# A change to a kernel

A Trainium2 kernel in raw Bass. Each change is traced through the code before it is run; then its result is given, and at the end why.

## The inputs

From the reference program:

~~~python
D_MODEL = 1024
BATCH = 1
SEQ = 512
DEPTH = 1
CHUNK = 64
HEAD_DIM = 64
D_A = 384
HEADS_A = D_A // HEAD_DIM
D_B = 256
HEADS_B = D_B // HEAD_DIM
D_C = 384
HEADS_C = D_C // HEAD_DIM
D_MIX = D_A + D_B + D_C
IN_COLS = 2 * D_A + 3 * D_B + 2 * D_C
CONV_A_WIDTH = 31
CONV_B_WIDTH = 3
SG_BLOCK = 128
PEER_HEADS = 8
D_KEY = 256
N_KEYS = 128
N_EXPERTS = N_KEYS * N_KEYS
TOPK = 16
PEER_BLOCK = 128
PLE_DIM = 256
EPS = 1e-6
DEPTH_2 = 2
N_A_LAYERS = DEPTH_2 // 2
N_B_LAYERS = DEPTH_2 - N_A_LAYERS
SSM_DIM = D_MODEL
SSM_GROUP_DIM = 16
SSM_GROUPS = SSM_DIM // SSM_GROUP_DIM
SSM_STATE = 64
SSM_CHUNK = 128
N_HEADS = 8
Q_BLOCK = 128
REL_BUCKETS = 32
REL_MAX_EXACT = REL_BUCKETS // 2
REL_MAX_DIST = 128
D_FF = 2816
CONV_WIDTH = 3
NEG_INF = -1e30
_drawn_inputs = setup_inputs
def setup_inputs(seed=0):
    out = dict(first_inputs(seed))
    for name, value in second_inputs(seed + 1).items():
        if name != "x":
            out[name + "_2"] = value
    return out
def setup_inputs(seed=0):
    import zlib
    import numpy as np
    out = dict(_drawn_inputs(seed))
    spreads = {}
    factors = {'ln_a_b': 5.007,
     'ln_c_g': 4.753,
     'ln_c_b': 8.0,
     'g_ffn': 5.452,
     'g_ple': 6.415,
     'ssm_norm_2': 5.335,
     'ssm_lambda_re_2': 64.0,
     'k_norm_2': 9.032,
     'attn_norm_2': 2.739,
     'lambda_k1_2': 4.478,
     'lambda_k2_2': 5.076,
     'ple_norm_2': 5.181,
     'subln_2': 3.206,
     'ffn_conv_b_2': 3.332}
    for name, (base, spread) in spreads.items():
        noise = np.random.default_rng([zlib.crc32(name.encode()), seed]).standard_normal(out[name].shape)
        drawn = base * np.exp(spread * noise) if base else spread * noise
        out[name] = __import__('jax').numpy.asarray(drawn.astype(out[name].dtype))
    for name, factor in factors.items():
        out[name] = (out[name] * factor).astype(out[name].dtype)
    return out
~~~

## The kernel

This version passes the check below. Parts that the changes do not touch are left out, as marked.

~~~python
import math
from contextlib import ExitStack
import numpy as np
import concourse.bass as bass
from concourse import mybir
F32 = mybir.dt.float32
F16, BF16 = mybir.dt.float16, mybir.dt.bfloat16
U32 = mybir.dt.uint32
ALU = mybir.AluOpType
ACT = mybir.ActivationFunctionType
AX = mybir.AxisListType.X
P = 128
SEQ, D = 512, 1024
KT = D // P
# ... lines 15 to 21 left out
HEADS, TOPK, NKEYS = 8, 16, 128
# ... lines 23 to 25 left out
CH = 8
NCH = SEQ // CH
# ... lines 28 to 46 left out
NSLOT = NBANK = 4
NSPLIT = 2
# ... lines 49 to 51 left out
STAGES = ["setup", "mixer", "w_out", "w_q", "peer", "ple_a", "final_a", "ssm_in", "ssm", "glu",
          "up0", "down0", "ple0", "kv", "attn", "attn_o", "up1", "down1", "ple1"]
LAYER_STAGE = {"w_in": "mixer", "w_k": "kv", "w_v": "kv", "attn_q": "kv"}
def build(nc, A, first=0, last=99):
    stages = [s for i, s in enumerate(STAGES) if i == 0 or first <= i <= last]
    SLAB0, TILE0, SLABS, KTILES, TILES = {}, {}, {}, {}, {}
# ... lines 58 to 60 left out
        if LAYER_STAGE.get(name, name) in stages:
# ... lines 62 to 64 left out
    def used(s):
        return s - FIRST + 1
    def full(s):
        return s // NSLOT + (1 if s % NSLOT >= FIRST % NSLOT and FIRST < NSLOT else 0)
    NORM = {}
# ... lines 70 to 72 left out
    PLES = [name for name in ("ple_a", "ple0", "ple1") if name in stages]
    ctx = ExitStack()
    with ctx:
        def sb(name, shape, dt=F32):
            return ctx.enter_context(nc.sbuf_tensor(name, shape, dt))
        def sem(name):
            return ctx.enter_context(nc.semaphore(name))
        hT = sb("hT", [P, KT, SEQ])
        aT = sb("aT", [P, KT, SEQ])
# ... lines 82 to 84 left out
        sq = sb("sq", [P, 2, SEQ])
# ... lines 86 to 89 left out
        blk64 = consts[:, 2 * P:3 * P]
# ... lines 91 to 93 left out
        eps = sb("eps", [P, 1])
        ones_row = sb("ones_row", [1, P])
        idx = sb("idx", [P, 2, TOPK], U32)
        Z = sb("Z", [P, FT * SEQ])
        R = sb("R", [P, 22528])
        banks = [ctx.enter_context(nc.psum_tensor(f"bank{i}", [P, SEQ], F32)) for i in range(8)]
# ... lines 100 to 114 left out
        xs = parts_of(R, 14848, KT, SEQ)
        wsp = parts_of(R, 18944, NSPLIT, WSLOT)
        def col(name, i=0, n=1):
            return cols[:, COLS[name] + i:COLS[name] + i + n]
# ... lines 119 to 123 left out
        stage_done = sem("stage_done")
        loaded = sem("loaded")
        w_full = [sem(f"w_full{i}") for i in range(NSLOT)]
        w_used = sem("w_used")
        mm_done = sem("mm_done")
        evac_done = sem("evac_done")
        sumsq = sq[:, 0, :]
        ss_ready, stat_mm = sem("ss_ready"), sem("stat_mm")
        rs_ready, a_ready = sem("rs_ready"), sem("a_ready")
        setup_ready = sem("setup_ready")
        out_stored = sem("out_stored")
# ... lines 135 to 146 left out
        vld, in_mm, in_ev = sem("vld"), sem("in_mm"), sem("in_ev")
        y_val, conv_ready = sem("y_val"), sem("conv_ready")
        m_ready, gm_mm, gm_used, g_c, g_sq, g_rs, g_out = [sem(n) for n in
            ("m_ready", "gm_mm", "gm_used", "g_c", "g_sq", "g_rs", "g_out")]
        v_mm, v_ev, v_act, v_norm, mix_mm, mix_used = [sem(n) for n in
# ... lines 152 to 181 left out
        keys_loaded = sem("keys_loaded")
        u_full = [sem(f"u_full{i}") for i in range(RING)]
        v_full = [sem(f"v_full{i}") for i in range(RING)]
        u_used, v_used = sem("u_used"), sem("v_used")
        q_cur, sc_mm, sc_used, top_done, ex_done, dots_done, gelu_done, actg_done, diag_done, out_used, idx_ready = [
            sem(n) for n in ("q_cur", "sc_mm", "sc_used", "top_done", "ex_done", "dots_done", "gelu_done",
                             "actg_done", "diag_done", "out_used", "idx_ready")]
        nt_mm, nt_ev, back_mm, back_used = sem("nt_mm"), sem("nt_ev"), sem("back_mm"), sem("back_used")
# ... lines 190 to 193 left out
        p_loaded, sg_ready, p_split = sem("p_loaded"), sem("sg_ready"), sem("p_split")
        split_done, x_split = sem("split_done"), sem("x_split")
        SPLITS = [name for name in ("w_out", "glu", "attn_o") if name in stages]
        beat, beats = sb("beat", [P, 3]), sem("beats")
        uperm = view(Z, 0, KT, SEQ)
# ... lines 199 to 226 left out
        [ssm_loaded, u_stored, u_back, powers_ready, g_ready, e_ready, h_mm, h_ev, bt_mm, t_mm, bt_ev, te_ev, s_v_mm, vs_ready, vp_mm,
         yv_ready, yp_mm, x_ready, y_mm, yo_ev, y_stored, y_back, y_total, ph_ready, tab_ready, prep] = [
            sem(n) for n in ("ssm_loaded", "u_stored", "u_back", "powers_ready", "g_ready", "e_ready", "h_mm", "h_ev", "bt_mm", "t_mm",
# ... lines 230 to 233 left out
        c_ready, g_conv, g_act, prod_done = [sem(n) for n in ("c_ready", "g_conv", "g_act", "prod_done")]
        KQ = view(Z, 0, 2 * HEADS, SEQ)
        vt = view(R, 0, NT, D)
        a2s = parts_of(R, 4096, KT, SEQ)
        vf = view(R, 8192, KT, SEQ)
        gs, gi = rstd, xt
# ... lines 240 to 249 left out
        ss = view(R, 5120, 2, SEQ)
        ee = view(R, 6144, 2, 2, SEQ)
        att = view(R, 8192, 2, SEQ)
        attT = view(R, 9216, 2, NT, P)
# ... lines 254 to 262 stand in the diff
        GATED = [name for name in ("ple_a", "glu", "ple0", "ple1") if name in stages]
        FFNS = [name for name in ("up0", "up1") if name in stages]
        TURN = 1.0 / (2.0 * math.pi)
        ROUND = 1.5 * 2.0 ** 23
        PI_HI, PI_LO = 6.28125, 2.0 * math.pi - 6.28125
        PI_MAX = 3.1415925
        block = ctx.enter_context(nc.Block())
# ... lines 270 to 276 stand in the diff
        @block.sync
        def _(sp):
            def stream(name):
                s0, n = SLAB0[name], SLABS[name]
                k = KTILES[name] * P
                W = A[name]
                straight = n if s0 % NSLOT or n % NSLOT else NSLOT if s0 - NSLOT < FIRST else 0
                for i in range(straight):
                    s = s0 + i
                    if s - NSLOT >= FIRST:
                        sp.wait_ge(split_done, used(s - NSLOT))
                    sp.dma_start(wring[:, s % NSLOT, 0:k], W[i]).then_inc(w_full[s % NSLOT], 16)
                if straight == n:
                    return
                with sp.Fori(0, (n - straight) // NSLOT) as r:
                    for u in range(NSLOT):
                        sp.wait_ge(split_done, r * NSLOT + used(s0 + straight + u - NSLOT))
                        sp.dma_start(wring[:, u, 0:k], W[r * NSLOT + (straight + u)]).then_inc(w_full[u], 16)
# ... lines 295 to 297 left out
            if stage("mixer"):
# ... lines 299 to 302 left out
            if stage("w_out"):
                stream("w_out")
            if stage("w_q"):
                sp.wait_ge(stage_done, after("mixer"))
                sp.dma_start(keysT, A["keysT"]).then_inc(keys_loaded, 16)
                sp.dma_start(iota16, A["iota16"]).then_inc(keys_loaded, 16)
                stream("w_q")
            def flat(t, n):
                return t.ap()[n].rearrange("a b -> (a b)")
            for name in stages:
                before = stages[stages.index(name) - 1]
# ... lines 314 to 320 stand in the diff
                    sp.wait_ge(stage_done, after(before))
                    sp.dma_start(sbc, A["ssm_bc"]).then_inc(ssm_loaded, 16)
                    sp.dma_start(spar, A["ssm_par"]).then_inc(ssm_loaded, 16)
                    sp.dma_start(kpow, A["ssm_k"]).then_inc(ssm_loaded, 16)
                    sp.dma_start(jnum, A["ssm_j"]).then_inc(ssm_loaded, 16)
                    stream(name)
                    for n in range(KT):
                        sp.wait_ge(evac_done, used(TILE0[name] + n))
                        sp.dma_start(flat(uD, n).rearrange("(s p j) -> p s j", p=P, j=NCH),
                                     uperm[:, n, :].rearrange("p (s j) -> p s j", j=NCH)).then_inc(u_stored, 16)
# ... lines 331 to 333 left out
                if name == "ssm":
                    for n in range(KT):
# ... lines 336 to 338 left out
                        sp.dma_start(uall[:, n, :].rearrange("p (s j) -> p s j", j=NCH),
                                     flat(yD, n).rearrange("(s p j) -> p s j", p=P, j=NCH)).then_inc(y_back, 16)
                if name == "kv":
                    stream("w_k")
                    sp.wait_ge(stage_done, after(before))
                    sp.dma_start(relb[0:BUCKETS, :].rearrange("b (h p) -> b h p", p=P), A["relb"])\
                      .then_inc(kv_loaded, 16)
                    sp.dma_start(onehot, A["onehot"]).then_inc(kv_loaded, 16)
                    sp.dma_start(lamv, A["lam"]).then_inc(kv_loaded, 16)
                    stream("w_v")
                    stream("attn_q")
                    sp.wait_ge(b_ev, HEADS)
                    sp.dma_start(biasD.ap().rearrange("p (h m) -> p h m", m=SKEW), bias_sb).then_inc(b_stored, 16)
# ... lines 352 to 358 stand in the diff
        def _(pe):
            def norm_stats(i):
                pe.wait_ge(ss_ready, i + 1)
                pe.matmul(banks[5][:, :], onesD, sumsq, start=True, stop=True).then_inc(stat_mm, 1)
            def free_bank(t, r, step):
                if step or t - NBANK >= FIRST:
                    pe.wait_ge(evac_done, r * step + used(t - NBANK))
            PARTS = ((0, 0), (0, 1), (1, 0))
            def product(bank, slot, k0, n, x, ready=None, base=0, start=True, stop=True, first_of_slab=True):
                for k in range(n):
                    if ready is not None:
                        pe.wait_ge(ready, base + k + 1)
                    for p, (i, j) in enumerate(PARTS):
                        w, v = wsp[:, slot, i, (k0 + k) * P:(k0 + k + 1) * P], x[:, k, j, :]
                        mm = pe.matmul(bank[:, :], low(w) if i else w, low(v) if j else v,
                                       start=(start and k == 0 and p == 0), stop=(stop and k == n - 1 and p == 2))
                        if k == 0 and p == 0 and first_of_slab:
                            mm.then_inc(w_used, 1)
                return mm
            def plain(name, x, ready=None, base=0):
                n, s0, t0, kt = SLABS[name], SLAB0[name], TILE0[name], KTILES[name]
                if s0 % NSLOT or n % NSLOT:
                    for i in range(n):
                        s, t = s0 + i, t0 + i
                        pe.wait_ge(split_done, used(s))
                        free_bank(t, 0, 0)
                        product(banks[t % NBANK], s % NSPLIT, 0, kt, x, ready if i == 0 else None, base)\
                            .then_inc(mm_done, 1)
                    return
                with pe.Fori(0, n // NSLOT) as r:
                    for u in range(NSLOT):
                        pe.wait_ge(split_done, r * NSLOT + used(s0 + u))
                        free_bank(t0 + u, r, NSLOT)
                        product(banks[u], u % NSPLIT, 0, kt, x, ready if u == 0 else None, base).then_inc(mm_done, 1)
            def paired(name, x, ready, base):
                n, s0, t0 = SLABS[name], SLAB0[name], TILE0[name]
                with pe.Fori(0, n // NSLOT) as r:
                    for u in range(NSLOT):
                        pe.wait_ge(split_done, r * NSLOT + used(s0 + u))
                        free_bank(t0 + 2 * u, r, 2 * NSLOT)
# ... lines 399 to 404 stand in the diff
                n, s0, t0, kt = SLABS[name], SLAB0[name], TILE0[name], KTILES[name]
                with pe.Fori(0, n // (2 * NSLOT)) as r:
                    for u in range(NBANK):
                        free_bank(t0 + u, r, NBANK)
                        for half in range(2):
                            v = 2 * u + half
                            pe.wait_ge(split_done, r * (2 * NSLOT) + used(s0 + v))
                            mm = product(banks[u], v % NSPLIT, 0, kt, x[:, half * kt:(half + 1) * kt, :, :],
                                         start=(half == 0), stop=(half == 1))
                        mm.then_inc(mm_done, 1)
            pe.wait_ge(loaded, 48)
            barrier(pe, "setup")
            if stage("mixer"):
                norm_stats(NORM["mixer"])
                plain("w_in", xs, a_ready, KT * NORM["mixer"])
                pe.wait_ge(evac_done, used(TILE0["w_in"] + 17))
# ... lines 421 to 428 left out
                for i in range(TA):
                    if i:
                        pe.wait_ge(g_c, i)
                    pe.matmul(banks[4][:, :], blk64, ca[:, i, :], start=True, stop=True).then_inc(gm_mm, 1)
                    pe.wait_ge(g_sq, i + 1)
                    pe.matmul(banks[5][:, :], blk64, sq[:, i % 2, :], start=True, stop=True).then_inc(gm_mm, 1)
# ... lines 435 to 447 left out
                barrier(pe, "mixer")
            if stage("w_out"):
                plain("w_out", xs, x_split, KT * SPLITS.index("w_out"))
                barrier(pe, "w_out")
            if stage("w_q"):
# ... lines 453 to 462 left out
                barrier(pe, "w_q")
            if stage("peer"):
# ... lines 465 to 490 left out
                with pe.Fori(0, UNITS // 2 - 2) as i:
# ... lines 492 to 501 left out
                    for T in range(NT):
                        mm = pe.transpose(banks[6 + k % 2][:, T * P:(T + 1) * P], acc[:, T, k * P:(k + 1) * P], ident)
                    mm.then_inc(back_mm, 1)
# ... lines 505 to 511 stand in the diff
                if stage(f"up{i}"):
                    norm_stats(NORM[f"up{i}"])
                    plain(f"up{i}", xs, a_ready, KT * NORM[f"up{i}"])
                    barrier(pe, f"up{i}")
# ... lines 516 to 526 stand in the diff
                norm_stats(NORM["final_a"])
                barrier(pe, "final_a")
            if stage("ssm_in"):
                norm_stats(NORM["ssm_in"])
                plain("ssm_in", xs, a_ready, KT * NORM["ssm_in"])
                barrier(pe, "ssm_in")
            if stage("ssm"):
# ... lines 534 to 559 left out
                def recur(n, par, last=False):
# ... lines 561 to 583 left out
                    for g in range(GT):
                        out = banks[7][:, g * NCH:(g + 1) * NCH]
                        pe.matmul(out, Tg[:, par, g, :], uall[:, n, g * NCH:(g + 1) * NCH], start=True, stop=False)
                        mm = pe.matmul(out, row(emat[:, par, g, :, :]),
                                       xpad[:, g, 0:NCH], start=False, stop=True)
# ... lines 589 to 594 left out
                with pe.Fori(0, KT // 2 - 2) as i:
# ... lines 596 to 599 left out
                barrier(pe, "ssm")
            if stage("glu"):
                plain("glu", xs, x_split, KT * SPLITS.index("glu"))
                barrier(pe, "glu")
            feed_forward(0)
            if stage("ple0"):
                ple("ple0")
# ... lines 607 to 613 stand in the diff
                        b = 2 * T + c
                        if b >= 2:
                            pe.wait_ge(v2_ev, b - 1)
                        for k in range(4):
# ... lines 618 to 625 stand in the diff
                    if h >= 2:
                        pe.wait_ge(b_ev, h - 1)
                    pe.matmul(banks[h % 2][:, 0:SKEW], relb[:, h * P:(h + 1) * P], onehot,
                              start=True, stop=True).then_inc(b_mm, 1)
                barrier(pe, "kv")
            if stage("attn"):
# ... lines 632 to 676 left out
                barrier(pe, "attn")
            if stage("attn_o"):
                plain("attn_o", xs, x_split, KT * SPLITS.index("attn_o"))
                barrier(pe, "attn_o")
# ... lines 681 to 684 left out
        def _(ac):
            def norm_root(i):
                ac.wait_ge(stat_mm, i + 1)
                ac.activation(rstd[:, 1, :], banks[5][:, :], ACT.Sqrt, bias=eps[:, :]).then_inc(rs_ready, 1)
            def copies(name, out):
                t0, n = TILE0[name], TILES[name]
                with ac.Fori(0, n // NBANK) as r:
                    for u in range(NBANK):
                        ac.wait_ge(mm_done, r * NBANK + used(t0 + u))
                        ac.activation(out[:, r * NBANK + u, :], banks[u][:, :], ACT.Copy).then_inc(evac_done, 1)
            ac.wait_ge(loaded, 48)
            barrier(ac, "setup")
            if stage("mixer"):
                norm_root(NORM["mixer"])
                for i in range(TILES["w_in"]):
                    t = TILE0["w_in"] + i
                    ac.wait_ge(mm_done, used(t))
                    ac.activation(zt[:, i, :], banks[t % NBANK][:, :],
                                  ACT.Sigmoid if TA <= i < 2 * TA else ACT.Copy).then_inc(evac_done, 1)
                for T in range(NT):
                    ac.wait_ge(v_mm, T + 1)
                    ac.activation(vtok[:, T, :], banks[6 + T % 2][:, 0:D_C], ACT.Copy).then_inc(v_ev, 1)
                for i in range(TA):
# ... lines 708 to 710 left out
                    ac.activation(sq[:, i % 2, :], ca[:, i, :], ACT.Square).then_inc(g_sq, 1)
# ... lines 712 to 714 left out
                    ac.activation(rstd[:, 1, :], banks[5][:, :], ACT.Sqrt, bias=eps[:, :]).then_inc(g_rs, 1)
# ... lines 716 to 721 left out
                barrier(ac, "mixer")
            if stage("w_out"):
                barrier(ac, "w_out")
            if stage("w_q"):
# ... lines 726 to 732 left out
                barrier(ac, "w_q")
            if stage("peer"):
# ... lines 735 to 743 left out
                def weights(n, par):
                    ac.wait_ge(dots_done, n + 1)
                    ac.activation(gel[:, par, :], act[:, par, :], ACT.Gelu_apprx_tanh).then_inc(gelu_done, 1)
# ... lines 747 to 771 left out
                barrier(ac, "peer")
            def sigmoids(name, gate):
                t0 = TILE0[name]
                for n in range(KT):
                    t = t0 + 2 * n + gate
                    ac.wait_ge(mm_done, used(t))
                    if n >= 2:
                        ac.wait_ge(evac_done, used(t0 + 2 * n - 3))
# ... lines 780 to 785 left out
            def feed_forward(i):
                if stage(f"up{i}"):
                    norm_root(NORM[f"up{i}"])
                    t0, base = TILE0[f"up{i}"], FT * FFNS.index(f"up{i}")
                    w2, b = COLS[f"ffn_w{i}"] + 2, COLS[f"ffn_b{i}"]
                    def pair(u, r=None):
                        for gv in range(2):
                            f = u if r is None else r * 2 + (u + 2)
                            ac.wait_ge(mm_done, f * 2 + used(t0 + gv))
                            if r is not None or base:
                                ac.wait_ge(prod_done, f + base - 1)
                            at = f * 2 + gv
                            ac.activation(conv[:, u, gv, :], banks[(2 * u + gv) % NBANK][:, :], ACT.Identity,
                                          bias=cols[:, bass.ds(at + b, 1)], scale=cols[:, bass.ds(at * 3 + w2, 1)])\
                              .then_inc(c_ready, 1)
                        ac.wait_ge(g_conv, f + (base + 1))
                        ac.activation(conv[:, u, 0, :], conv[:, u, 0, :], ACT.Gelu_apprx_tanh).then_inc(g_act, 1)
                    pair(0)
                    pair(1)
                    with ac.Fori(0, FT // 2 - 1) as r:
                        pair(0, r)
                        pair(1, r)
# ... lines 808 to 822 stand in the diff
                norm_root(NORM["final_a"])
                barrier(ac, "final_a")
            if stage("ssm_in"):
                norm_root(NORM["ssm_in"])
                ac.wait_ge(ssm_loaded, 64)
                ac.activation(small[:, 0, :], spar[:, 2, :], ACT.Exp).then_inc(prep, 1)
                for n in range(KT):
                    if n == NBANK:
# ... lines 831 to 835 left out
                        ac.activation(AR, AR, ACT.Sin, bias=halfpi[:, :], scale=-1.0)
                        ac.drain().then_inc(prep, 1)
                    t = TILE0["ssm_in"] + n
                    ac.wait_ge(mm_done, used(t))
                    ac.activation(uperm[:, n, :].rearrange("p (s j) -> p j s", j=NCH),
                                  banks[t % NBANK][:, :].rearrange("p (j s) -> p j s", s=CH), ACT.Copy)\
                      .then_inc(evac_done, 1)
                barrier(ac, "ssm_in")
            if stage("ssm"):
# ... lines 845 to 853 left out
                def input_matrices(n, par):
# ... lines 855 to 861 left out
                    ac.activation(hmat, banks[2][:, 0:P], ACT.Copy).then_inc(h_ev, 1)
                def output_matrices(n, par):
                    if not (isinstance(n, int) and n < 2):
                        ac.wait_ge(y_mm, n - 1)
                    for half in range(2):
                        ac.wait_ge(t_mm, n * 2 + (half + 1))
                        ac.activation(Tg[:, par, :, half * SEQ // 8:(half + 1) * SEQ // 8]
                                      .rearrange("p g (t c) -> p t g c", c=GC),
                                      banks[3 + 3 * half][:, :].rearrange("p (t g c) -> p t g c", g=GT, c=GC),
                                      ACT.Copy).then_inc(te_ev, 1)
                def recur(n, par, last=False):
# ... lines 873 to 875 left out
                    ac.activation(vs, banks[4][:, :], ACT.Copy).then_inc(vs_ready, 1)
# ... lines 877 to 883 left out
                    ac.activation(ysb[:, par, :], banks[7][:, :], ACT.Copy).then_inc(yo_ev, 1)
# ... lines 885 to 889 left out
                with ac.Fori(0, KT // 2 - 2) as i:
                    for par in range(2):
                        recur(i * 2 + (par + 2), par)
                recur(KT - 2, 0)
                recur(KT - 1, 1, True)
                for n in range(KT):
                    ac.wait_ge(y_total, n + 1)
                    ac.activation(aT[:, n, :].rearrange("p (j s) -> p j s", s=CH),
                                  uperm[:, n, :].rearrange("p (s j) -> p j s", j=NCH), ACT.Gelu_apprx_tanh)
                barrier(ac, "ssm")
            if stage("glu"):
                sigmoids("glu", 1)
                barrier(ac, "glu")
            feed_forward(0)
            if stage("ple0"):
                ple("ple0")
# ... lines 906 to 922 stand in the diff
                    ac.wait_ge(b_mm, h + 1)
                    ac.activation(bias_sb[:, h, :], banks[h % 2][:, 0:SKEW], ACT.Copy).then_inc(b_ev, 1)
                barrier(ac, "kv")
            if stage("attn"):
                def queries(h):
                    ac.activation(qh, KQ[:, h + HEADS, :], ACT.Copy)
                    ac.activation(kh, KQ[:, h, :], ACT.Copy)
                    ac.drain().then_inc(qh_ready, 1)
                def head_values(h):
                    ac.activation(vh, vt[:, :, bass.ds(h * P, P)], ACT.Copy).then_inc(vh_ready, 1)
                def exps(h, qt):
                    w = (qt + 1) * P
                    for c in range(2):
                        ac.wait_ge(mx_ready, h * 8 + (2 * qt + c + 1))
                        ac.activation(ee[:, qt % 2, c, 0:w], ss[:, c, 0:w], ACT.Exp, bias=nm[:, c, :],
# ... lines 938 to 942 left out
                def head(h, last=False):
# ... lines 944 to 954 left out
                    ac.activation(aT[:, h, :], banks[6][:, :], ACT.Copy).then_inc(o_ev, 1)
# ... lines 956 to 970 left out
                barrier(ac, "attn")
            if stage("attn_o"):
                barrier(ac, "attn_o")
# ... lines 974 to 977 left out
        def _(ve):
            def split_tile(dst, src):
                ve.drain()
                ve.tensor_copy(dst[:, 0, :], src)
                ve.drain()
                return ve.tensor_tensor(low(dst[:, 1, :]), src, dst[:, 0, :], ALU.subtract)
# ... lines 984 to 991 left out
            def squares_done(then):
                if then in NORM:
# ... lines 994 to 999 left out
            def norm_scale(i):
                ve.wait_ge(rs_ready, i + 1)
                ve.reciprocal(rstd[:, 0, :], rstd[:, 1, :])
                ve.drain()
            def norm_tiles(gains, parts, ready, out=None):
                for k in range(KT):
                    t = xt[:, k % 2, :] if out is None else out[:, k, :]
                    ve.scalar_tensor_tensor(t, hT[:, k, :], col(gains, k), rstd[:, 0, :], ALU.mult, ALU.mult)
                    split_tile(parts[:, k, :, :], t).then_inc(ready, 1)
# ... lines 1009 to 1016 stand in the diff
                squares_from_here(then)
                with ve.Fori(0, n // NBANK) as r:
                    for u in range(NBANK):
                        ve.wait_ge(mm_done, r * NBANK + used(t0 + u))
                        h = hT[:, r * NBANK + u, :]
                        ve.tensor_tensor(h, h, banks[u][:, :], ALU.add).then_inc(evac_done, 1)
                        if then in NORM:
                            add_square(h)
                squares_done(then)
            ve.memset(eps[:, :], EPS)
            ve.memset(ones_row[:, :], 1.0)
            ve.wait_ge(loaded, 48)
            if len(stages) > 1 and stages[1] in NORM:
                all_squares(stages[1])
            barrier(ve, "setup")
            if stage("mixer"):
                norm_apply(NORM["mixer"], "g_mix")
                ve.memset(ypad[:, :, 0:CONV_A - 1], 0.0)
                ve.memset(mpad[:, :, 0:CONV_B - 1], 0.0)
                ve.wait_ge(evac_done, used(TILE0["w_in"] + 2 * TA - 1))
# ... lines 1037 to 1050 left out
                ve.wait_ge(evac_done, used(TILE0["w_in"] + 11))
# ... lines 1052 to 1099 left out
                barrier(ve, "mixer")
            if stage("w_out"):
                split_input(y)
                residual("w_out", "w_q")
                barrier(ve, "w_out")
            if stage("w_q"):
                norm_apply(NORM["w_q"], "g_ffn", aT)
                barrier(ve, "w_q")
            if stage("peer"):
# ... lines 1109 to 1193 left out
                for k in range(KT):
                    ve.wait_ge(back_mm, k + 1)
                    ve.tensor_tensor(hT[:, k, :], hT[:, k, :], banks[6 + k % 2][:, :], ALU.add).then_inc(back_used, 1)
                    if "ple_a" in NORM:
                        add_square(hT[:, k, :])
                squares_done("ple_a")
                barrier(ve, "peer")
            def gated(name, gate, then):
                squares_from_here(then)
                t0, base = TILE0[name], KT * GATED.index(name)
                for n in range(KT):
                    t = t0 + 2 * n
                    ve.wait_ge(mm_done, used(t + 1))
                    ve.wait_ge(sg_ready, base + n + 1)
                    ve.tensor_tensor(pe_in[:, n % 2, :], sg[:, n % 2, :], banks[(t + 1 - gate) % NBANK][:, :],
                                     ALU.mult).then_inc(evac_done, 2)
                    ve.drain()
                    ve.tensor_tensor(hT[:, n, :], hT[:, n, :], pe_in[:, n % 2, :], ALU.add)
                    if then in NORM:
# ... lines 1213 to 1223 stand in the diff
                if stage(f"up{i}"):
                    norm_apply(NORM[f"up{i}"], f"ffn_norm{i}")
                    base = FT * FFNS.index(f"up{i}")
                    w0 = COLS[f"ffn_w{i}"]
                    with ve.Fori(0, FT // 2) as r:
                        for u in range(2):
                            for gv in range(2):
                                buf, bank = conv[:, u, gv, :], banks[(2 * u + gv) % NBANK]
# ... lines 1232 to 1236 left out
                                ve.scalar_tensor_tensor(buf[:, 2:], bank[:, 0:SEQ - 2], cols[:, bass.ds(at, 1)],
                                                        buf[:, 2:], ALU.mult, ALU.add).then_inc(evac_done, 1)
# ... lines 1239 to 1242 left out
                            ve.tensor_tensor(xt[:, u, :], conv[:, u, 0, :], conv[:, u, 1, :],
                                             ALU.mult).then_inc(prod_done, 1)
                            split_tile(ffz[:, r * 2 + u, :, :], xt[:, u, :])
                    barrier(ve, f"up{i}")
# ... lines 1247 to 1257 stand in the diff
                ve.tensor_scalar(n, n, ROUND, None, ALU.subtract)
                ve.drain()
                ve.scalar_tensor_tensor(x, n, -PI_HI, x, ALU.mult, ALU.add)
                ve.drain()
# ... lines 1262 to 1267 left out
            if stage("final_a"):
                norm_scale(NORM["final_a"])
                for k in range(KT):
                    ve.scalar_tensor_tensor(hT[:, k, :], hT[:, k, :], col("g_final", k), rstd[:, 0, :],
                                            ALU.mult, ALU.mult).then_inc(a_ready, 1)
                all_squares("ssm_in")
# ... lines 1274 to 1276 left out
            if stage("ssm_in"):
# ... lines 1278 to 1334 left out
                barrier(ve, "ssm_in")
            if stage("ssm"):
# ... lines 1337 to 1346 left out
                def recur(n, par, last=False):
# ... lines 1348 to 1365 left out
                    ve.tensor_tensor(xpad[:, :, 1:], t1.rearrange("p (g j) -> p g j", j=NCH),
                                     t2.rearrange("p (g j) -> p g j", j=NCH), ALU.subtract)
# ... lines 1368 to 1373 left out
                with ve.Fori(0, KT // 2 - 2) as i:
                    for par in range(2):
                        recur(i * 2 + (par + 2), par)
                recur(KT - 2, 0)
                recur(KT - 1, 1, True)
                ve.wait_ge(y_back, 16 * KT)
# ... lines 1380 to 1388 stand in the diff
            if stage("ple0"):
                ple("ple0", "ple_norm0", "kv")
            if stage("kv"):
                norm_apply(NORM["kv"], "kv_norm")
                norm_tiles("attn_norm", a2s, a2_ready)
                ve.wait_ge(kv_loaded, 48)
                ve.memset(relb[BUCKETS:BUCKETS + 1, :], NEG)
                ve.tensor_tensor(lamt[:, :, :], lamv[:, 0:4:2, :], lamv[:, 1:4:2, :], ALU.mult)
                ve.tensor_scalar(sub1[:, :], col("subln"), 1.0 - LAM_INIT, None, ALU.mult)
# ... lines 1398 to 1405 stand in the diff
                barrier(ve, "kv")
            if stage("attn"):
                ve.wait_ge(b_back, 16)
                ve.drain().then_inc(sc_free, NBANK)
# ... lines 1410 to 1453 left out
                head(0)
                with ve.Fori(0, HEADS - 2) as i:
                    head(i + 1)
# ... lines 1457 to 1465 stand in the diff
            if stage("ple1"):
                ple("ple1", "ple_norm1", None)
        @block.gpsimd
        def _(po):
            def tick():
                po.tensor_tensor(beat[:, 0:1], beat[:, 1:2], beat[:, 1:2], ALU.add)
                po.drain()
            def split(name):
                s0, n, w = SLAB0[name], SLABS[name], KTILES[name] * P
                def slab(s, r=0):
                    src, slot = wring[:, s % NSLOT, 0:w], s % NSPLIT
                    po.wait_ge(w_full[s % NSLOT], r * 16 + 16 * full(s))
                    if not (isinstance(r, int) and s - NSPLIT < FIRST):
                        po.wait_ge(w_used, r * NSLOT + used(s - NSPLIT + 1))
                    po.tensor_tensor(wsp[:, slot, 0, 0:w], src, one.broadcast_to([P, w]), ALU.mult)
                    po.drain()
                    po.tensor_tensor(low(wsp[:, slot, 1, 0:w]), src, wsp[:, slot, 0, 0:w], ALU.subtract)
                    po.drain().then_inc(split_done, 1)
                straight = n if s0 % NSLOT or n % NSLOT else NSLOT if s0 - NSPLIT < FIRST else 0
                for i in range(straight):
                    slab(s0 + i)
                if straight < n:
                    with po.Fori(0, (n - straight) // NSLOT) as r:
                        for u in range(NSLOT):
                            slab(s0 + straight + u, r)
            one = beat[:, 2:3]
# ... lines 1492 to 1507 stand in the diff
                    for k in range(TOPK):
                        slot = k % RING
                        if k % 4 == 0 and not (i is None and n == 0 and k < RING):
                            if i is not None:
                                po.wait_ge(beats, i * (2 * BEATS) + (par * BEATS + at + k // 4 + 1))
                            po.wait_ge(used_up, n * TOPK + (k - RING + 4))
                            if i is not None:
                                po.tensor_tensor(beat[:, 0:1], beat[:, 1:2], beat[:, 1:2], ALU.add)\
                                  .then_inc(beats, 1)
                        po.indirect_dma_start(ring[:, slot, :], None, table,
                                              bass.IndirectOffsetOnAxis(idx[:, par, k:k + 1], 0))\
                          .then_inc(arrived[slot], 16)
                def unit(n, par, i=None):
                    po.wait_ge(idx_ready, n + 1)
                    gather(uring, A["expert_u"], u_full, u_used, n, par, i, 0)
                    gather(vring, A["expert_v"], v_full, v_used, n, par, i, BEATS // 2)
                po.tensor_tensor(beat[:, 0:1], beat[:, 1:2], beat[:, 1:2], ALU.add).then_inc(beats, 1)
                unit(0, 0)
                unit(1, 1)
                with po.Fori(0, UNITS // 2 - 1) as i:
# ... lines 1528 to 1534 stand in the diff
                def matrices(n, par):
                    grp = bass.ds(n * GT, GT)
                    for dst, a1, b1, a2, b2, i0, op, used_up, count, ready in (
                            (gmat, AR, bb, AIs, bbp, 0, ALU.add, h_mm, n - 1, g_ready),
                            (emat, AR, Cm, AI, D2, CH, ALU.subtract, y_mm, n - 1, e_ready)):
                        if not isinstance(n, int):
                            po.wait_ge(used_up, count)
                            tick()
                        dst = dst[:, par, :, :, :]
                        po.tensor_tensor(dst, a1[:, grp, i0:i0 + CH].unsqueeze(3).broadcast_to([P, GT, CH, GC]),
                                         b1[:, grp, :].unsqueeze(2).broadcast_to([P, GT, CH, GC]), ALU.mult)
                        po.tensor_tensor(gtmp, a2[:, grp, i0:i0 + CH].unsqueeze(3).broadcast_to([P, GT, CH, GC]),
                                         b2[:, grp, :].unsqueeze(2).broadcast_to([P, GT, CH, GC]), ALU.mult)
                        po.drain()
                        po.tensor_tensor(dst, dst, gtmp, op)
                        po.drain().then_inc(ready, 1)
                if name in ("ple_a", "ssm_in", "glu", "up0", "down0", "ple0", "attn_o", "up1", "down1", "ple1"):
                    split(name)
                if name == "kv":
                    for layer in ("w_k", "w_v", "attn_q"):
                        split(layer)
                if name == "ssm_in":
                    po.wait_ge(powers_ready, 1)
                    matrices(0, 0)
                    matrices(1, 1)
                if name == "ssm":
# ... lines 1561 to 1567 stand in the diff
              "iota16": (P, TOPK), "expert_u": (NKEYS * NKEYS, D), "expert_v": (NKEYS * NKEYS, D)}
    for name, n, k, _ in LAYERS:
        shapes[name] = (n, P, k * P)
    for name in ("ple_a", "ple0", "ple1"):
        shapes["p_" + name] = (P, 2, SEQ)
    shapes.update({"ssm_par": (P, 3, GROUPS), "ssm_bc": (P, 4, GROUPS, GC),
                   "ssm_k": (P, 2 * CH), "ssm_j": (P, NCH), "lam": (P, 4, HD), "relb": (BUCKETS, HEADS, P),
# ... lines 1575 to 1583 left out
def _lay_out(inputs):
# ... lines 1585 to 1607 left out
    for i in range(2):
        out[f"ple{i}"] = gated(g["ple_w_gate_2"][i], g["ple_w_proj_2"][i])
        out[f"p_ple{i}"] = tiles(g["p_2"][i, 0].T)
        up = slabs(g["ffn_w_up_2"][i])
# ... lines 1612 to 1620 left out
    glu = slabs(permuted(g["ssm_w_glu_2"][0], 0))
# ... lines 1622 to 1678 left out
~~~

## The check

Each version is built for the chip and then run in the instruction-level simulator with its race detector on. The run must end, and the outputs must be finite and agree with the reference within bounds. A version can fail by a data race, a semaphore race, a deadlock, NaN or inf, wrong values, a read of memory that it has not written, or a refusal by the build. The simulator fills memory that was never written with NaN and refuses most reads of bytes that still belong to an earlier tile.

## Change 1, to the kernel above

~~~diff
--- before.py
+++ after.py
@@ -254,9 +254,9 @@
         nm = view(R, 10240, 2, 1)
         sm = view(R, 10242, 2, 2)
         rr = view(R, 10246, 2, 1)
-        [kv_loaded, a2_ready, v2_mm, v2_ev, gq_ready, gq_mm, gq_sqrt, gq_out, lam_ready, lam_exp, b_mm, b_ev, b_stored,
+        [kv_loaded, a2_ready, v2_mm, v2_ev, gq_ready, gq_free, x_gelu, gq_mm, gq_sqrt, gq_out, lam_ready, lam_exp, b_mm, b_ev, b_stored,
          b_back, at_sc, rel_ready, sc_free, mx_ready, exp_done, cb_done, tr_mm, tr_ev, pv_mm, o_ev, qh_ready, vh_ready] = [
-            sem(n) for n in ("kv_loaded", "a2_ready", "v2_mm", "v2_ev", "gq_ready", "gq_mm", "gq_sqrt", "gq_out",
+            sem(n) for n in ("kv_loaded", "a2_ready", "v2_mm", "v2_ev", "gq_ready", "gq_free", "x_gelu", "gq_mm", "gq_sqrt", "gq_out",
                              "lam_ready", "lam_exp", "b_mm", "b_ev", "b_stored", "b_back", "at_sc", "rel_ready", "sc_free",
                              "mx_ready", "exp_done", "cb_done", "tr_mm", "tr_ev", "pv_mm", "o_ev", "qh_ready",
                              "vh_ready")]
@@ -270,7 +270,7 @@
         def stage(name):
             return name in stages
         def after(name):
-            return 4 * len([s for s in stages if STAGES.index(s) <= STAGES.index(name)])
+            return 3 * len([s for s in stages if STAGES.index(s) <= STAGES.index(name)])
         def barrier(eng, name):
             eng.drain().then_inc(stage_done, 1)
             eng.wait_ge(stage_done, after(name))
@@ -314,7 +314,8 @@
                 if name in ("glu", "up0", "down0", "attn_o", "up1", "down1"):
                     stream(name)
                 if name in PLES:
-                    sp.wait_ge(stage_done, after(before))
+                    up = {"ple0": "up0", "ple1": "up1"}.get(name, before)
+                    sp.wait_ge(stage_done, after(up))
                     sp.dma_start(pT, A["p_" + name]).then_inc(p_loaded, 16)
                     stream(name)
                 if name == "ssm_in":
@@ -352,7 +353,7 @@
                     sp.wait_ge(b_stored, 16)
                     sp.dma_start(near_bias, bass.AP(biasD, P - 1, [[HEADS * SKEW - 1, P], [SKEW, HEADS], [1, 2 * P]]))\
                       .then_inc(b_back, 16)
-            sp.wait_ge(stage_done, 4 * len(stages))
+            sp.wait_ge(stage_done, 3 * len(stages))
             sp.dma_start(A["outT"], hT[:, :, :]).then_inc(out_stored, 16)
             sp.wait_ge(out_stored, 16)
         @block.tensor
@@ -399,6 +400,8 @@
                         product(banks[2 * u % NBANK], u % NSPLIT, 0, KT, x, ready if u == 0 else None, base)\
                             .then_inc(mm_done, 1)
                         free_bank(t0 + 2 * u + 1, r, 2 * NSLOT)
+                        if u == 0:
+                            pe.wait_ge(p_split, PLES.index(name) + 1)
                         product(banks[(2 * u + 1) % NBANK], u % NSPLIT, KT, 2, ps, first_of_slab=False)\
                             .then_inc(mm_done, 1)
             def halves(name, x):
@@ -505,7 +508,6 @@
                 barrier(pe, "peer")
             def ple(name):
                 norm_stats(NORM[name])
-                pe.wait_ge(p_split, PLES.index(name) + 1)
                 paired(name, xs, a_ready, KT * NORM[name])
                 barrier(pe, name)
             def feed_forward(i):
@@ -516,11 +518,11 @@
                 if stage(f"down{i}"):
                     halves(f"down{i}", ffz)
                     barrier(pe, f"down{i}")
-            def group_stat(m, mean):
+            def group_stat(m, mean, u=None):
+                b = (m if u is None else u) % 2
                 pe.wait_ge(gq_ready, m + 1)
-                if m >= 2:
-                    pe.wait_ge(gq_sqrt, m - 1)
-                pe.matmul(banks[4 + m % 2][:, :], mean, sq[:, m % 2, :], start=True, stop=True).then_inc(gq_mm, 1)
+                pe.wait_ge(gq_free, m + 1)
+                pe.matmul(banks[4 + b][:, :], mean, sq[:, b, :], start=True, stop=True).then_inc(gq_mm, 1)
             if stage("ple_a"):
                 ple("ple_a")
             if stage("final_a"):
@@ -607,7 +609,12 @@
             if stage("kv"):
                 norm_stats(NORM["kv"])
                 plain("w_k", xs, a_ready, KT * NORM["kv"])
-                plain("w_v", xs)
+                with pe.Fori(0, SLABS["w_v"] // NSLOT) as r:
+                    for u in range(NSLOT):
+                        pe.wait_ge(split_done, r * NSLOT + used(SLAB0["w_v"] + u))
+                        free_bank(TILE0["w_v"] + u, r, NSLOT)
+                        product(banks[u], u % NSPLIT, 0, KT, xs).then_inc(mm_done, 1)
+                        group_stat(r * NSLOT + u, blk64, u)
                 plain("attn_q", a2s, a2_ready, 0)
                 for T in range(NT):
                     for c in range(2):
@@ -618,8 +625,7 @@
                             mm = pe.transpose(banks[6 + c][:, k * P:(k + 1) * P], vf[:, 4 * c + k, T * P:(T + 1) * P],
                                               ident)
                         mm.then_inc(v2_mm, 1)
-                        group_stat(2 * b, blk64)
-                        group_stat(2 * b + 1, blk64)
+                        group_stat(HEADS + b, blk64)
                 pe.wait_ge(kv_loaded, 48)
                 pe.wait_ge(rel_ready, 1)
                 for h in range(HEADS):
@@ -808,15 +814,13 @@
                     barrier(ac, f"up{i}")
                 if stage(f"down{i}"):
                     barrier(ac, f"down{i}")
-            def group_square(m, x):
-                if m >= 2:
-                    ac.wait_ge(gq_mm, m - 1)
-                ac.activation(sq[:, m % 2, :], x, ACT.Square).then_inc(gq_ready, 1)
-            def group_sqrt(m):
+            def group_square(m, x, u=None):
+                ac.wait_ge(gq_free, m + 1)
+                ac.activation(sq[:, (m if u is None else u) % 2, :], x, ACT.Square).then_inc(gq_ready, 1)
+            def group_sqrt(m, u=None):
+                b = (m if u is None else u) % 2
                 ac.wait_ge(gq_mm, m + 1)
-                if m >= 2:
-                    ac.wait_ge(gq_out, m - 1)
-                ac.activation(gs[:, m % 2, :], banks[4 + m % 2][:, :], ACT.Sqrt, bias=eps[:, :]).then_inc(gq_sqrt, 1)
+                ac.activation(gs[:, b, :], banks[4 + b][:, :], ACT.Sqrt, bias=eps[:, :]).then_inc(gq_sqrt, 1)
             if stage("ple_a"):
                 ple("ple_a")
             if stage("final_a"):
@@ -906,17 +910,22 @@
             if stage("kv"):
                 norm_root(NORM["kv"])
                 copies("w_k", KQ[:, 0:HEADS, :])
-                copies("w_v", vf)
+                ac.drain()
+                with ac.Fori(0, HEADS // NBANK) as r:
+                    for u in range(NBANK):
+                        m = r * NBANK + u
+                        group_square(m, KQ[:, m, :], u)
+                        ac.wait_ge(mm_done, r * NBANK + used(TILE0["w_v"] + u))
+                        ac.activation(vf[:, m, :], banks[u][:, :], ACT.Copy).then_inc(evac_done, 1)
+                        group_sqrt(m, u)
                 copies("attn_q", KQ[:, HEADS:, :])
                 ac.drain()
                 for b in range(2 * NT):
-                    group_square(2 * b, KQ[:, 2 * b, :])
-                    group_square(2 * b + 1, KQ[:, 2 * b + 1, :])
+                    group_square(HEADS + b, KQ[:, HEADS + b, :])
                     ac.wait_ge(v2_mm, b + 1)
                     ac.activation(vt[:, b // 2, (b % 2) * SEQ:(b % 2 + 1) * SEQ], banks[6 + b % 2][:, :], ACT.Copy)\
                       .then_inc(v2_ev, 1)
-                    group_sqrt(2 * b)
-                    group_sqrt(2 * b + 1)
+                    group_sqrt(HEADS + b)
                 ac.wait_ge(lam_ready, 1)
                 ac.activation(lams[:, 2:4, :], lams[:, 0:2, :], ACT.Exp).then_inc(lam_exp, 1)
                 for h in range(HEADS):
@@ -1009,8 +1018,10 @@
             def norm_apply(i, gains, out=None):
                 norm_scale(i)
                 norm_tiles(gains, xs, a_ready, out)
-            def split_input(src):
+            def split_input(src, ready=None):
                 for k in range(KT):
+                    if ready is not None:
+                        ve.wait_ge(ready, k + 1)
                     split_tile(xs[:, k, :, :], src[:, k, :]).then_inc(x_split, 1)
             def residual(name, then):
                 t0, n = TILE0[name], TILES[name]
@@ -1213,11 +1224,11 @@
                         add_square(hT[:, n, :])
                 squares_done(then)
             def ple(name, gains, then):
-                norm_apply(NORM[name], gains)
                 ve.wait_ge(p_loaded, 16 * (PLES.index(name) + 1))
                 split_tile(ps[:, 0, :, :], pT[:, 0, :])
                 split_tile(ps[:, 1, :, :], pT[:, 1, :])
                 ve.drain().then_inc(p_split, 1)
+                norm_apply(NORM[name], gains)
                 gated(name, 0, then)
                 barrier(ve, name)
             def feed_forward(i):
@@ -1247,11 +1258,13 @@
                 if stage(f"down{i}"):
                     residual(f"down{i}", f"ple{i}")
                     barrier(ve, f"down{i}")
-            def group_scale(m, x, gain):
+            def group_scale(m, x, gain, u=None):
+                b = (m if u is None else u) % 2
                 ve.wait_ge(gq_sqrt, m + 1)
-                ve.reciprocal(gi[:, m % 2, :], gs[:, m % 2, :])
-                ve.drain()
-                ve.scalar_tensor_tensor(x, x, gain, gi[:, m % 2, :], ALU.mult, ALU.mult).then_inc(gq_out, 1)
+                ve.reciprocal(gi[:, b, :], gs[:, b, :])
+                ve.drain().then_inc(gq_free, 1)
+                ve.scalar_tensor_tensor(x, x, gain, gi[:, b, :], ALU.mult, ALU.mult)
+                ve.drain()
             def reduce_angle(x, n):
                 ve.tensor_scalar(n, x, TURN, ROUND, ALU.mult, ALU.add)
                 ve.drain()
@@ -1380,9 +1393,12 @@
                 for n in range(KT):
                     ve.scalar_tensor_tensor(uperm[:, n, :], uperm[:, n, :], col("ssm_d", n), uall[:, n, :],
                                             ALU.mult, ALU.add).then_inc(y_total, 1)
+                if stage("glu"):
+                    split_input(aT, x_gelu)
                 barrier(ve, "ssm")
             if stage("glu"):
-                split_input(aT)
+                if not stage("ssm"):
+                    split_input(aT)
                 gated("glu", 1, "up0")
                 barrier(ve, "glu")
             feed_forward(0)
@@ -1398,8 +1414,12 @@
                 ve.drain().then_inc(rel_ready, 1)
                 ve.tensor_reduce(lams[:, 0:2, 0], lamt[:, :, :], AX, ALU.add)
                 ve.drain().then_inc(lam_ready, 1)
-                for m in range(2 * HEADS):
-                    group_scale(m, KQ[:, m, :], col("k_norm" if m < HEADS else "q_norm"))
+                ve.drain().then_inc(gq_free, 2)
+                with ve.Fori(0, HEADS // NBANK) as r:
+                    for u in range(NBANK):
+                        group_scale(r * NBANK + u, KQ[:, r * NBANK + u, :], col("k_norm"), u)
+                for m in range(HEADS, 2 * HEADS):
+                    group_scale(m, KQ[:, m, :], col("q_norm"))
                 ve.wait_ge(lam_exp, 1)
                 ve.scalar_tensor_tensor(nlam[:, :], lams[:, 3, :], -LAM_INIT, lams[:, 2, :],
                                         ALU.add, ALU.subtract)
@@ -1457,9 +1477,10 @@
                 head(HEADS - 1, last=True)
                 for h in range(HEADS):
                     group_scale(2 * HEADS + h, aT[:, h, :], sub1[:, :])
+                    if stage("attn_o"):
+                        split_tile(xs[:, h, :, :], aT[:, h, :]).then_inc(x_split, 1)
                 barrier(ve, "attn")
             if stage("attn_o"):
-                split_input(aT)
                 residual("attn_o", "up1")
                 barrier(ve, "attn_o")
             feed_forward(1)
@@ -1492,16 +1513,13 @@
             po.memset(beat[:, 0:2], 0.0)
             po.memset(one, 1.0)
             po.drain()
-            barrier(po, "setup")
             if stage("mixer"):
                 split("w_in")
-                barrier(po, "mixer")
             if stage("w_out"):
                 split("w_out")
-                barrier(po, "w_out")
             if stage("w_q"):
                 split("w_q")
-                barrier(po, "w_q")
+                po.wait_ge(stage_done, after("w_q"))
             if stage("peer"):
                 BEATS = 2 * TOPK // 4
                 def gather(ring, table, arrived, used_up, n, par, i, at):
@@ -1528,7 +1546,7 @@
                     for par in range(2):
                         unit(i * 2 + (par + 2), par, i)
                 po.wait_ge(beats, (UNITS - 2) * BEATS + 1)
-                barrier(po, "peer")
+                po.wait_ge(stage_done, after("peer"))
             for name in stages[1 + stages.index("peer") if "peer" in stages else 1:]:
                 if name in ("mixer", "w_out", "w_q", "peer"):
                     continue
@@ -1561,7 +1579,8 @@
                     with po.Fori(0, KT // 2 - 1) as i:
                         for par in range(2):
                             matrices(i * 2 + (par + 2), par)
-                barrier(po, name)
+                if name in ("ssm_in", "ssm", "kv", "attn"):
+                    po.wait_ge(stage_done, after(name))
 def _ins():
     shapes = {"xT": (P, KT, SEQ), "cols": (P, NCOLS), "consts": (P, 5 * P + 1),
               "wsT": (P, HEADS_C, P), "vrows": (P, 2, D_C), "b_s": (1, HEADS_C * P), "keysT": (P, 2 * HEADS, P),
~~~

### Trace

1. Hunks in the diff's order.
 - Names: semaphores `gq_free` and `x_gelu` are added to both the list and the `sem(n)` string list, in the same positions.
 - `after`: 4 becomes 3 per stage. SP's `pT` load for ple0/ple1 now waits on up0/up1. The final SP wait is 3 per stage.
 - PE: the `p_split` wait moves from `ple` into `paired`. `group_stat` waits `gq_free` and takes `u`. The `w_v` loop is written out with `group_stat` inside, on banks 4/5. The later `group_stat` is one per b.
 - ACT: `group_square` and `group_sqrt` are regated. The `w_v` loop interleaves square, copy and sqrt into `sq`, `vf` and `gs`.
 - DVE: `split_input` takes `ready`; `ple` splits `ps` first; `group_scale` increments `gq_free`. `split_input(aT, x_gelu)` moves into ssm. The kv scales m = 0..7 run in a Fori.
 - Pool: barriers removed, some replaced by plain waits.

2. Stage counter. `barrier` increments `stage_done` once per engine. Pool's calls are removed for "setup", "mixer", "w_out", "w_q", "peer" and in the tail loop, leaving PE, ACT and DVE: 3 per stage. For setup, `after` = 3. No engine passes stage s before all three arrive, so increments of two stages cannot mix. SP only waits, and its last wait, `3 * len(stages)`, matches 3 arrivals per stage. This agrees.

3. Pool without barriers. Can `slab` overrun a `wsp` slot? It waits `w_used` >= `used(s - NSPLIT + 1)`, that is the first matmul of slab s-1. PE matmuls complete in program order, so slab s-2's products are then finished and its slot is free. Input side: `w_full[s % NSLOT]` at 16 times `full(s)`. Before peer, Pool waits `after("w_q")`; after it, `after("peer")`. Later it waits after ssm_in, ssm, kv and attn. Whether a mixer view overlaps `R` from 18944 stands in left-out lines, so nothing is concluded there.

4. `p_split` move. DVE's `ple` waits `p_loaded`, splits both `pT` tiles, drains, increments `p_split`, then runs `norm_apply`. PE now does the norm and reaches the wait at u == 0 before the first `ps` product. Does SP block? Its ple0 wait is `after("up0")`, after `stream("down0")`; Pool splits down0 independently of ple0. No cycle. What else may live in `pT`'s bytes during down0 is not printed.

5. kv group chain. DVE does `ve.drain().then_inc(gq_free, 2)` after `norm_apply`, `norm_tiles` and the small work.
 - m=0: ACT `group_square` needs 1, writes `sq[0]`, `gq_ready`=1; copies bank 0 to `vf`. PE does product 0 before `group_stat(0)`, so ACT's `mm_done` wait does not depend on the stat. PE writes bank 4, `gq_mm`=1. ACT's sqrt gives `gq_sqrt`=1.
 - DVE takes the reciprocal, drains, `gq_free`=3.
 - m=2 needs 3, which frees `sq[0]`, bank 4, `gs[0]` and `gi[0]` together.
 - m=4, second trip with r=1: needs 5 = 2 plus scales 0..2. m=7 needs 8.
 - m=8..15: straight code, one per b, the last needing 16 = 2 plus scales 0..13.
 - attn: `2 * HEADS + h` needs 17+h; 16 scales give 18, so heads continue.
 Could DVE's wait for `kv_loaded` 48 block? SP issues those loads after `stream("w_k")`, which needs only Pool and PE's w_k; `a_ready` comes earlier from DVE. It completes.

6. Aliases in that chain: `gs, gi = rstd, xt`. ACT's first write of `gs` follows `gq_mm`, which follows `gq_free`, incremented by a drain after DVE's last use of `rstd` and `xt`. Bank 5 was read by `norm_root` before the kv copies on ACT, and `group_stat(1)` follows ACT's later square. Ordered.

7. New name `x_gelu`. Who writes it? DVE in ssm only waits on it:
 `if stage("glu"): split_input(aT, x_gelu)`, with
 `if ready is not None: ve.wait_ge(ready, k + 1)`.
 The first wait is `x_gelu` >= 1. The producer should be ACT's loop:
 `ac.wait_ge(y_total, n + 1)` then `ac.activation(aT[:, n, :]..., uperm[:, n, :]..., ACT.Gelu_apprx_tanh)`, followed by `barrier(ac, "ssm")`. That activation carries no `.then_inc`. It lies in printed text between the ACT hunks at 808 and 906, and no hunk touches it.

8. Could another instruction raise it? The name is new in this diff, so no left-out line, being unchanged, can name it. Its added occurrences are the list, the string list and the DVE call. Could it be an alias by position? In the list and the strings it stands after `gq_free` in both, so it is its own semaphore. Could SP or Pool raise it? Neither hunk does. The value stays 0.

9. Following it. DVE issues 8 `y_total` increments, then blocks at `x_gelu` >= 1 with k = 0. ACT computes all 8 gelu tiles, drains, increments `stage_done` and waits `after("ssm")`. PE arrives and waits too. The total for ssm is short by DVE's one arrival, so PE and ACT never pass, Pool waits at `after("ssm")`, and SP eventually waits on `split_done`, whose slabs of glu are never split. No other path releases DVE. Is the branch taken? The default `first=0, last=99` includes both "ssm" and "glu". A partial build that holds only one of the two would skip it, but the full kernel does not.

10. Remaining places. In attn, `split_tile(xs[:, h], aT[:, h])` follows a drain in `group_scale` and increments `x_split` 8 times, matching `KT * SPLITS.index("attn_o")` as the base; `residual("attn_o")` follows. It is reached only after ssm. In glu, `if not stage("ssm")` leaves the split to ssm, with the same count of 8. `gq_free` has one incrementer, DVE, and each increment is on a drain, so no wait on it is ambiguous.

11. Weighing. The missing producer of `x_gelu` is certain on every schedule of the full kernel. The possible overlaps of early Pool or SP work with views in left-out lines are only unresolved, not shown. The forecast is that the Vector engine stops at its first `x_gelu` wait in ssm and the whole kernel hangs.

Verdict before the run: it deadlocks (chance of passing: 3 in 100).

### Result

The version deadlocked.

~~~text
DeadlockException: Deadlock detected!
simulate(): machine quiescent with 5 timeline(s) still parked — deadlock:
  The program has branches, so an instruction said to be still to come may never run.
  Core 0: DVE is stuck at I-8552 (Drain, just before kernel.py:990): x_gelu (Sem209) is 0 and must be >= 1. Nothing found on this core adds to it.
  Core 0: ACT is stuck at I-6386 (EventSemaphore, just before kernel.py:786): stage_done (Sem100) is 26 and must be >= 27. PE I-3500 (Drain, just before kernel.py:363) would add 1, but comes 109 instructions after I-3364, where PE is stuck; 30 more instructions would add to it.
  Core 0: PE is stuck at I-3364 (RegisterMove, just after kernel.py:589): stage_done (Sem100) is 26 and must be >= 27. ACT I-6408 (Drain, just before kernel.py:694) would add 1, but comes 16 instructions after I-6386, where ACT is stuck; 30 more instructions would add to it.
  Core 0: SP is stuck at I-11666 (FusedRegOps, just before kernel.py:294): split_done (Sem170) is 58 and must be >= 59. PL I-11128 (Drain, just before kernel.py:1501) would add 1, but comes 7 instructions after I-11111, where PL is stuck; 43 more instructions would add to it.
  Core 0: PL is stuck at I-11111 (RegisterMove): stage_done (Sem100) is 26 and must be >= 27. ACT I-6408 (Drain, just before kernel.py:694) would add 1, but comes 16 instructions after I-6386, where ACT is stuck; 30 more instructions would add to it.
~~~

## Trying a fix

Steps 7 to 9 found this: DVE waits for `x_gelu` >= 1 at 0, leaving `stage_done` at 26 of 27. ACT's Gelu must supply one increment per tile. The same slip, in partial builds only: `attn_o` without `attn` has no `x_split` producer; the guarded split supplies it.

~~~diff
--- before.py
+++ after.py
@@ -900,5 +900,6 @@
                     ac.wait_ge(y_total, n + 1)
                     ac.activation(aT[:, n, :].rearrange("p (j s) -> p j s", s=CH),
-                                  uperm[:, n, :].rearrange("p (s j) -> p j s", j=NCH), ACT.Gelu_apprx_tanh)
+                                  uperm[:, n, :].rearrange("p (s j) -> p j s", j=NCH), ACT.Gelu_apprx_tanh)\
+                      .then_inc(x_gelu, 1)
                 barrier(ac, "ssm")
             if stage("glu"):
@@ -1482,4 +1483,6 @@
                 barrier(ve, "attn")
             if stage("attn_o"):
+                if not stage("attn"):
+                    split_input(aT)
                 residual("attn_o", "up1")
                 barrier(ve, "attn_o")
~~~

ACT raises `x_gelu` once as each of 8 tiles completes, and DVE's k-th wait counts exactly the tiles it reads. All `y_total` increments precede the first wait, so no cycle forms. DVE's arrival then makes 27. The guarded split changes nothing in the full kernel. Later code has not run: a left-out wait on `gq_out`, which nothing printed now raises, or an overlap in `R` could still fail. Chance of passing: 85 in 100.

The patched version passed the check.

The run confirms the full kernel to its end, on the simulator only, not on a chip. The increment cures the fault and gives up none of the change: each split still waits for its own tile. `if not stage("attn")` is false in the full build, so the guarded `split_input(aT)` never ran and is not proven; that no left-out line raises `x_split` there is a guess. No left-out `gq_out` wait stopped this build.

## Why change 1 failed

A wait needs an increment that can reach it. The rule comes from the code and the message; the instruction stream holds no increment of this semaphore, so a chip would hang too (not run). Before the change `split_input(aT)` stood behind the ssm barrier, which ordered the read of `aT` after ACT's writes without a semaphore per tile.

The trace in hindsight. The forecast was right. Step 7 decided it by matching the wait with the activation that should raise it, and step 8 ruled out unseen producers because the name is new in this diff. Step 9 gave the chain of stalls.

Step 5 is false in one detail, which does not bear on the hang: `gq_free` at 3 does not free `gi[0]`, because the drain that raises it comes before the `ve.scalar_tensor_tensor` that reads `gi`. In this chain only DVE writes `gi`, and the `ve.drain()` that ends `group_scale` orders its reuse.

Steps 3, 4 and 11 left open whether early Pool or SP work overlaps views in left-out lines. The patched version keeps those changes and passes, which settles them for the simulator only. Step 5's `gq_free` chain lies after the hang, so only the patched version exercised it.

To carry over. When a change makes a consumer wait on a new semaphore, find the instruction that increments that semaphore, and check that it can run before the wait has passed. An unchanged line cannot name a semaphore that the diff introduces, but an unchanged helper can raise one that a changed call passes to it, as `norm_tiles` raises its `ready`; so follow the arguments too. Here the only call that passes `x_gelu` is `split_input(aT, x_gelu)`, which only waits on it.
